# A change to a kernel

A Trainium2 kernel in Tile for eight cores. Each change is traced through the code before it is run; then its result is given, and at the end why.

## The inputs

From the reference program:

~~~python
D_MODEL = 1024
BATCH = 1
SEQ = 512
DEPTH = 2
CHUNK = 64
Q_BLOCK = 128
HEAD_DIM = 64
D_MIX = D_MODEL
A_HEADS = 6
A_LEFT_CHUNKS = 8
A_REL_MAX = 128
A_NUM_REL = CHUNK + A_REL_MAX
B_HEADS = 5
IDX_HEADS = 8
IDX_DIM = 32
TOPK_MAX = 256
C_HEADS = 5
C_Q_RANK = 384
C_KV_RANK = 256
C_NOPE = 64
C_ROPE = 32
C_V = 64
D_FF = 2816
ROPE_THETA = 10000.0
EPS = 1e-6
NEG = -1e30
A_W = A_HEADS * HEAD_DIM
B_W = B_HEADS * HEAD_DIM
C_W = C_HEADS * C_V
IN_SIZES = (A_W, A_W, A_W, B_W, B_W, B_W, IDX_HEADS * IDX_DIM, IDX_DIM, IDX_HEADS,
            C_Q_RANK, C_KV_RANK, C_ROPE)
D_IN = 3 * A_W + 3 * B_W + IDX_HEADS * IDX_DIM + IDX_DIM + IDX_HEADS + C_Q_RANK + C_KV_RANK + C_ROPE
kernel_name = "hybrid_streaming_chunkattn_dsa_mla_macaron"
_drawn_inputs = setup_float32
def setup_float32(seed: int = 0) -> dict:
    key = jax.random.key(0)
    ks = jax.random.split(key, 20)
    f32 = jnp.float32
    def nrm(k, shape, scale):
        return jax.random.normal(k, shape, f32) * scale
    def gain(k, n):
        return 1.0 + 0.02 * jax.random.normal(k, (DEPTH, n), f32)
    return {
        "x": jax.random.normal(ks[0], (BATCH, SEQ, D_MODEL), f32),
        "ffn1_norm": gain(ks[1], D_MODEL),
        "ffn1_w_gate": nrm(ks[2], (DEPTH, D_MODEL, D_FF), D_MODEL ** -0.5),
        "ffn1_w_up": nrm(ks[3], (DEPTH, D_MODEL, D_FF), D_MODEL ** -0.5),
        "ffn1_w_down": nrm(ks[4], (DEPTH, D_FF, D_MODEL), D_FF ** -0.5),
        "mix_norm": gain(ks[5], D_MODEL),
        "w_in": nrm(ks[6], (DEPTH, D_MODEL, D_IN), D_MODEL ** -0.5),
        "a_rel_bias": nrm(ks[7], (DEPTH, A_HEADS, A_NUM_REL), 0.1),
        "c_q_norm": gain(ks[8], C_Q_RANK),
        "c_kv_norm": gain(ks[9], C_KV_RANK),
        "c_w_uq": nrm(ks[10], (DEPTH, C_Q_RANK, C_HEADS * (C_NOPE + C_ROPE)), C_Q_RANK ** -0.5),
        "c_w_ukv": nrm(ks[11], (DEPTH, C_KV_RANK, C_HEADS * (C_NOPE + C_V)), C_KV_RANK ** -0.5),
        "w_out": nrm(ks[12], (DEPTH, D_MIX, D_MODEL), D_MIX ** -0.5),
        "ffn2_norm": gain(ks[13], D_MODEL),
        "ffn2_w_gate": nrm(ks[14], (DEPTH, D_MODEL, D_FF), D_MODEL ** -0.5),
        "ffn2_w_up": nrm(ks[15], (DEPTH, D_MODEL, D_FF), D_MODEL ** -0.5),
        "ffn2_w_down": nrm(ks[16], (DEPTH, D_FF, D_MODEL), D_FF ** -0.5),
        "final_norm": 1.0 + 0.02 * jax.random.normal(ks[17], (D_MODEL,), f32),
    }
def setup_float32(seed=0):
    import zlib
    import numpy as np
    out = dict(_drawn_inputs(seed))
    spreads = {}
    factors = {'ffn1_norm': 3.369,
     'mix_norm': 3.299,
     'a_rel_bias': 5.274,
     'c_q_norm': 8.0,
     'c_kv_norm': 8.0,
     'ffn2_norm': 4.291,
     'final_norm': 2.871}
    for name, (base, spread) in spreads.items():
        noise = np.random.default_rng([zlib.crc32(name.encode()), seed]).standard_normal(out[name].shape)
        drawn = base * np.exp(spread * noise) if base else spread * noise
        out[name] = __import__('jax').numpy.asarray(drawn.astype(out[name].dtype))
    for name, factor in factors.items():
        out[name] = (out[name] * factor).astype(out[name].dtype)
    return out
def setup_inputs():
    return {k: jnp.asarray(v).astype(jnp.bfloat16) for k, v in setup_float32(0).items()}
~~~

## The kernel

This version passes the check below.

~~~python
import numpy as np
import ml_dtypes
import concourse.bass as bass
from concourse import mybir
F16 = mybir.dt.float16
F32 = mybir.dt.float32
BF = mybir.dt.bfloat16
ACT = mybir.ActivationFunctionType
ALU = mybir.AluOpType
AX = mybir.AxisListType
PSUM = bass.MemoryType.PSUM
G8 = [list(range(8))]
ALL = ("core_a", "core_b", "hbm")
EPS = 1e-6
NSTEP = 19
def input_shard_spec():
    return {
        "x": (None, ALL, None),
        "ffn1_w_gate": (None, None, ALL),
        "ffn1_w_up": (None, None, ALL),
        "ffn1_w_down": (None, ALL, None),
        "ffn2_w_gate": (None, None, ALL),
        "ffn2_w_up": (None, None, ALL),
        "ffn2_w_down": (None, ALL, None),
    }
def _tables():
    bf = ml_dtypes.bfloat16
    t = {}
    pos = np.arange(512, dtype=np.float32)
    def rope_tab(d):
        inv = np.float32(10000.0) ** (-np.arange(0, d, 2, dtype=np.float32) / np.float32(d))
        ang = (pos[:, None] * inv[None, :]).astype(np.float32)
        rows = np.arange(128) % d % (d // 2)
        return np.cos(ang)[:, rows].T, np.sin(ang)[:, rows].T
    c64, s64 = rope_tab(64)
    c32, s32 = rope_tab(32)
    tab = np.stack([c64, s64, c32, s32], 1).astype(np.float32)
    t["rope"] = np.ascontiguousarray(tab.reshape(128, 4, 8, 64).transpose(2, 0, 1, 3))
    def rperm(d):
        m = np.zeros((128, 128), np.float32)
        h = d // 2
        for o in range(128):
            i = o % d
            if i < h:
                m[o + h, o] = -1.0
            else:
                m[o - h, o] = 1.0
        return m
    i64 = np.eye(64, dtype=np.float32)
    ii = np.concatenate([i64, i64], 0)
    t["cf"] = np.concatenate([rperm(64), rperm(32), ii, np.ones((128, 128), np.float32)], 1)
    jj = np.zeros((128, 128), np.float32)
    jj[:64, :64] = i64[::-1]
    jj[64:, 64:] = i64[::-1]
    two = np.zeros((128, 128), np.float32)
    two[:64, :64] = i64
    two[:64, 64:] = i64
    msel = np.zeros((128, 256), np.float32)
    msel[0, :] = 1.0
    msel[0, :64] = 0.0
    t["cb"] = np.concatenate([np.eye(128, dtype=np.float32), jj, two, np.ones((128, 128), np.float32), msel], 1).astype(bf)
    t["p2"] = np.ascontiguousarray(np.broadcast_to(2.0 ** -np.arange(1, NSTEP + 2), (64, NSTEP + 1))).astype(np.float32)
    t["ch"] = np.eye(128, dtype=np.float32).astype(np.float16)
    mask = np.where((np.arange(512) // 64)[None, :] <= np.arange(8)[:, None], 0.0, -1e30)
    t["mask"] = np.ascontiguousarray(np.broadcast_to(mask[:, None, :], (8, 128, 512))).astype(bf)
    m = np.zeros((8, 192, 576), np.float32)
    for r in range(8):
        tt = np.arange(576)
        rel = 64 * r + 63 - tt
        m[r, np.clip(rel, -63, 128) + 63, tt] = 1.0
    t["toep"] = np.ascontiguousarray(m.reshape(8, 2, 96, 576).transpose(0, 2, 1, 3)).astype(bf)
    return t
def kernel(tc, ins, outs):
    nc = tc.nc
    V, S, P, GP = nc.vector, nc.scalar, nc.tensor, nc.gpsimd
    tabs = {k: nc.inline_tensor(v, name="tab_" + k) for k, v in _tables().items()}
    from contextlib import ExitStack
    with ExitStack() as es:
        cpool = es.enter_context(tc.tile_pool(name="const", bufs=1))
        wpool = es.enter_context(tc.tile_pool(name="ffw", bufs=2))
        apool = es.enter_context(tc.tile_pool(name="atw", bufs=1))
        spool = es.enter_context(tc.tile_pool(name="sb", bufs=1))
        tpool = es.enter_context(tc.tile_pool(name="tmp", bufs=1))
        t2pool = es.enter_context(tc.tile_pool(name="tmp2", bufs=2))
        fpool = es.enter_context(tc.tile_pool(name="tmpf", bufs=5))
        ps = es.enter_context(tc.tile_pool(name="ps", bufs=6, space=PSUM))
        pm = es.enter_context(tc.tile_pool(name="pm", bufs=2, space=PSUM))
        def acc():
            return ps.tile([128, 512], F32, name="acc")
        def sm():
            return pm.tile([128, 512], F32, name="sm")
        pid = nc.sync.partition_id()
        xtok = spool.tile([64, 1024], BF, name="tok")
        nc.sync.dma_start(out=xtok[:], in_=ins["x"][0])
        cb = cpool.tile([128, 768], BF, name="cb")
        nc.sync.dma_start(out=cb[:], in_=tabs["cb"][:, :])
        idb, jjb, twob, oneb = (cb[:, i * 128:(i + 1) * 128] for i in range(4))
        msel = cb[:, 512:768]
        gst = cpool.tile([66, 128], BF, name="gst")
        goff = {}
        row = 0
        for nm in ("ffn1_norm", "mix_norm", "ffn2_norm", "c_q_norm", "c_kv_norm", "final_norm"):
            src = ins[nm]
            if nm == "final_norm":
                v = src[:].rearrange("(t p) -> t p", p=128)
            else:
                v = src[:, :].rearrange("l (t p) -> (l t) p", p=128)
            n = v.shape[0]
            nc.sync.dma_start(out=gst[row:row + n, :], in_=v)
            goff[nm] = (row, n // 2 if nm != "final_norm" else n)
            row += n
        cf = cpool.tile([128, 448], F32, name="cf")
        nc.sync.dma_start(out=cf[:], in_=tabs["cf"][:, :])
        r64, r32, ii2, onef = cf[:, 0:128], cf[:, 128:256], cf[:, 256:320], cf[:, 320:448]
        idh = cpool.tile([128, 128], F16, name="idh")
        nc.sync.dma_start(out=idh[:], in_=tabs["ch"][:, :])
        ffw, attw = {}, {}
        pend = []
        issued = []
        DEP = mybir.DependencyInfo(mybir.DependencyClass.Sync, mybir.DependencyReason.DATA)
        OUTST = 3
        def later(out, in_):
            pend.append((out, in_))
        def pump(n, after=None):
            for i in range(min(n, len(pend))):
                out, in_ = pend.pop(0)
                d = nc.sync.dma_start(out=out, in_=in_)
                if after is not None and i == 0:
                    tc.add_manual_dep(d.ins, after.ins.name, DEP, reason="prefetch window")
                if len(issued) >= OUTST:
                    tc.add_manual_dep(d.ins, issued[-OUTST].ins.name, DEP, reason="few prefetches in flight")
                issued.append(d)
        def plan_ffn(l, which):
            g = wpool.tile([128, 8, 352], BF, name="wg")
            u = wpool.tile([128, 8, 352], BF, name="wu")
            d = wpool.tile([128, 3, 1024], BF, name="wd")
            wg_, wu_ = ins[which + "_w_gate"], ins[which + "_w_up"]
            for h in range(2):
                for t, w_ in ((g, wg_), (u, wu_)):
                    later(t[:, h * 4:(h + 1) * 4, :], w_[l, h * 512:(h + 1) * 512].rearrange("(k p) f -> p k f", p=128))
            wdn = ins[which + "_w_down"][l]
            later(d[:, 0:2, :], wdn[0:256, :].rearrange("(k p) f -> p k f", p=128))
            later(d[0:96, 2, :], wdn[256:352, :])
            ffw[l, which] = (g, u, d)
        def plan_att(l):
            wt = apool.tile([128, 8, 3080], BF, name="win")
            for c0, c1 in ((1152, 3080), (0, 1152)):
                for k in range(8):
                    later(wt[:, k, c0:c1], ins["w_in"][l, k * 128:(k + 1) * 128, c0:c1])
            w = [wt[:, k, :] for k in range(8)]
            uq = apool.tile([128, 3, 480], BF, name="uq")
            ukv = apool.tile([128, 2, 640], BF, name="ukv")
            later(uq[:], ins["c_w_uq"][l].rearrange("(k p) f -> p k f", p=128))
            later(ukv[:], ins["c_w_ukv"][l].rearrange("(k p) f -> p k f", p=128))
            attw[l] = [w, wt, uq, ukv]
        def plan_wo(l):
            wo = apool.tile([128, 8, 1024], BF, name="wo")
            for t in range(0, 8, 2):
                later(wo[:, t:t + 2, :], ins["w_out"][l, t * 128:(t + 2) * 128].rearrange("(k p) f -> p k f", p=128))
            attw[l].append(wo)
        def repl_att(l):
            w, wt, uq, ukv = attw[l]
            wrep = apool.tile([128, 8, 2, 4, 32], BF, name="wrep")
            uqn = apool.tile([128, 3, 5, 64], BF, name="uqn")
            ukn = apool.tile([128, 2, 5, 64], BF, name="ukn")
            uqr = apool.tile([128, 3, 5, 4, 32], BF, name="uqr")
            for i, c in ((0, 2368), (1, 3048)):
                GP.tensor_copy(wrep[:, :, i, :, :], wt[:, :, c:c + 32].unsqueeze(2).to_broadcast([128, 8, 4, 32]))
            GP.tensor_copy(ukn[:], ukv[:].rearrange("p k (h c) -> p k h c", c=128)[:, :, :, 0:64])
            uqv = uq[:].rearrange("p k (h c) -> p k h c", c=96)
            GP.tensor_copy(uqn[:], uqv[:, :, :, 0:64])
            for k in range(3):
                GP.tensor_copy(uqr[:, k], uqv[:, k, :, 64:96].unsqueeze(2).to_broadcast([128, 5, 4, 32]))
            attw[l] = [w, wrep, uqn, uqr, ukn, ukv]
        plan_ffn(0, "ffn1")
        pump(6)
        ropet = cpool.tile([128, 4, 64], F32, name="ropet")
        nc.sync.dma_start(out=ropet[:], in_=tabs["rope"][bass.ds(pid, 1)].rearrange("o p a b -> (o p) a b"))
        maskt = cpool.tile([128, 512], BF, name="maskt")
        nc.sync.dma_start(out=maskt[:], in_=tabs["mask"][bass.ds(pid, 1)].rearrange("o p a -> (o p) a"))
        toep = fpool.tile([96, 2, 576], BF, name="f2k")
        nc.sync.dma_start(out=toep[:], in_=tabs["toep"][bass.ds(pid, 1)].rearrange("o p a b -> (o p) a b"))
        brow = cpool.tile([12, 192], BF, name="brow")
        nc.sync.dma_start(out=brow[:], in_=ins["a_rel_bias"][:, :, :].rearrange("l h r -> (l h) r"))
        gps = pm.tile([128, 66], BF, name="sm")
        P.transpose(gps[:], gst[:], idb[0:66, 0:66])
        gains = cpool.tile([128, 66], F32, name="gains")
        V.tensor_copy(gains[:], gps[:])
        def gain(nm, l):
            r0, n = goff[nm]
            return gains[:, r0 + l * n: r0 + (l + 1) * n]
        xps = pm.tile([128, 8, 64], BF, name="sm")
        for k in range(8):
            P.transpose(xps[:, k, :], xtok[:, k * 128:(k + 1) * 128], idb[0:64, 0:64])
        xT = spool.tile([128, 8, 64], F32, name="xT")
        V.tensor_copy(xT[:], xps[:])
        mhalf = cpool.tile([64, 1], F32, name="mhalf")
        GP.memset(mhalf[:], -0.5)
        p2 = cpool.tile([64, NSTEP + 1], F32, name="p2")
        nc.sync.dma_start(out=p2[:], in_=tabs["p2"][:, :])
        QD = cpool.tile([128, 2, 8, 128], F16, name="QD")
        GP.memset(QD[:], 0.0)
        QI = cpool.tile([128, 2, 8, 64], F16, name="QI")
        GP.memset(QI[:], 0.0)
        XB = cpool.tile([128, 6, 64], F32, name="XB")
        GP.memset(XB[:], 0.0)
        bps = pm.tile([96, 2, 12], BF, name="sm")
        for i in range(2):
            P.transpose(bps[:, i, :], brow[:, i * 96:(i + 1) * 96], idb[0:12, 0:12])
        bT = cpool.tile([96, 2, 12], BF, name="bT")
        V.tensor_copy(bT[:], bps[:])
        ev = fpool.tile([12, 576], BF, name="f2k")
        for c0, c1 in ((0, 288), (288, 576)):
            p_ = sm()
            for i in range(2):
                P.matmul(p_[0:12, 0:288], lhsT=bT[:, i, :], rhs=toep[:, i, c0:c1], start=(i == 0), stop=(i == 1))
            V.tensor_copy(ev[:, c0:c1], p_[0:12, 0:288])
        edr = nc.dram_tensor("edr", [12, 576], BF)
        nc.sync.dma_start(out=edr[:, :], in_=ev[:])
        bias = {}
        for l in range(2):
            bt = cpool.tile([128, 3, 512], BF, name=f"bias{l}")
            base = edr[:, :]
            for t in range(3):
                for g in range(2):
                    hrow = l * 6 + 2 * t + g
                    src = bass.AP(base.tensor, hrow * 576, [[1, 64], [1, 512]])
                    nc.sync.dma_start(out=bt[g * 64:(g + 1) * 64, t, :], in_=src)
            GP.tensor_tensor(bt[:], bt[:], maskt[:].unsqueeze(1).to_broadcast([128, 3, 512]), op=ALU.add)
            bias[l] = bt
        def exchange(*jobs):
            with tc.collective(replica_groups=G8, shared_outs=[j[0] for j in jobs], sems=len(jobs)) as cc:
                for (o, i, kw), sem in zip(jobs, cc.sems):
                    inc = cc.remote_dma_broadcast_einops(o, i, remote_sem=sem, **kw)
                    cc.wait_inc(sem, inc, acquire=[o])
        def norm(x, nt, gn, precise):
            D = nt * 128
            hn = max(1, nt // 2)
            sq = fpool.tile([128, nt, 64], F32, name="f2k")
            p_ = sm()
            for k0, k1 in ((0, hn), (hn, nt)):
                S.activation(sq[:, k0:k1, :], x[:, k0:k1, :], ACT.Square)
                for k in range(k0, k1):
                    P.matmul(p_[0:64, 0:1], lhsT=sq[:, k, :], rhs=onef[:, 0:1], start=(k == 0), stop=(k == nt - 1))
            xg = fpool.tile([128, nt, 64], F32, name="f2k")
            for k0, k1 in ((0, hn), (hn, nt)):
                V.tensor_tensor(xg[:, k0:k1, :], x[:, k0:k1, :], gn[:, k0:k1].unsqueeze(2).to_broadcast([128, k1 - k0, 64]), op=ALU.mult)
            v = tpool.tile([64, 1], F32, name="nv")
            V.tensor_scalar(v[:], p_[0:64, 0:1], 1.0 / D, EPS, op0=ALU.mult, op1=ALU.add)
            rs = tpool.tile([64, 1], F32, name="nrs")
            GP.tensor_tensor(rs[:], v[:], mhalf[:], op=ALU.pow)
            dr = tpool.tile([64, 64], F32, name="ndr")
            V.tensor_scalar(dr[:], ii2[0:64, :], rs[:], None, op0=ALU.mult)
            p2_ = sm()
            P.matmul(p2_[:, 0:64], lhsT=onef[0:64, :], rhs=dr[:], start=True, stop=True)
            hi = tpool.tile([128, nt, 64], F16, name=f"nhi{nt}")
            lo = tpool.tile([128, nt, 64], F16, name=f"nlo{nt}") if precise else None
            for k0, k1 in ((0, hn), (hn, nt)):
                rb = p2_[:, 0:64].unsqueeze(1).to_broadcast([128, k1 - k0, 64])
                if not precise:
                    V.tensor_tensor(hi[:, k0:k1, :], xg[:, k0:k1, :], rb, op=ALU.mult)
                    continue
                V.tensor_tensor(xg[:, k0:k1, :], xg[:, k0:k1, :], rb, op=ALU.mult)
                S.copy(hi[:, k0:k1, :], xg[:, k0:k1, :])
                V.tensor_tensor(lo[:, k0:k1, :], xg[:, k0:k1, :], hi[:, k0:k1, :], op=ALU.subtract)
            return hi, lo
        def ffn(l, which, precise, npre=0):
            wg, wu, wd = ffw[l, which]
            parts = norm(xT[:], 8, gain(which + "_norm", l), precise)
            parts = [p_ for p_ in parts if p_ is not None]
            HT = []
            jobs = []
            for i, p_ in enumerate(parts):
                big = spool.tile([128, 2, 8, 256], F16, name=f"b{i}")
                for h in range(2):
                    t = big[:, h]
                    HT.append(t)
                    jobs.append((t, p_[:, h * 4:(h + 1) * 4, :].rearrange("p a b -> p (a b)"), dict(repeat="R p c -> S p R c")))
            exchange(*jobs)
            np_ = len(parts)
            G = [acc() for _ in range(3)]
            U = [acc() for _ in range(3)]
            MS = (128, 128, 96)
            for i in range(np_):
                for h in range(2):
                    ht = HT[2 * i + h].rearrange("p r (k t) -> p r k t", k=4)
                    for f in range(3):
                        for w, o in ((wg, G[f]), (wu, U[f])):
                            for k in range(4):
                                mm1 = P.matmul(o[0:MS[f], :], lhsT=w[:, h * 4 + k, f * 128:f * 128 + MS[f]], rhs=ht[:, :, k, :],
                                         start=(i == 0 and h == 0 and k == 0), stop=(i == np_ - 1 and h == 1 and k == 3))
                                if npre:
                                    pump(npre, mm1)
                                    npre = 0
            acts = []
            for f in range(3):
                M = MS[f]
                th = fpool.tile([128, 512], F32, name="f2k")
                S.activation(th[0:M, :], G[f][0:M, :], ACT.Tanh, scale=0.5)
                a1 = fpool.tile([128, 512], F32, name="f2k")
                V.scalar_tensor_tensor(a1[0:M, :], th[0:M, :], 1.0, G[f][0:M, :], op0=ALU.add, op1=ALU.mult)
                hi = spool.tile([128, 512], F16, name=f"ah{f}")
                if precise:
                    a2 = fpool.tile([128, 512], F32, name="f2k")
                    V.tensor_tensor(a2[0:M, :], a1[0:M, :], U[f][0:M, :], op=ALU.mult)
                    S.copy(hi[0:M, :], a2[0:M, :])
                    lo = spool.tile([128, 512], F16, name=f"al{f}")
                    V.tensor_tensor(lo[0:M, :], a2[0:M, :], hi[0:M, :], op=ALU.subtract)
                    acts.append((hi, lo))
                else:
                    V.tensor_tensor(hi[0:M, :], a1[0:M, :], U[f][0:M, :], op=ALU.mult)
                    acts.append((hi,))
            yp = [spool.tile([128, 2, 8, 256], F16, name=f"b{2 + i}") for i in range(np_)]
            yr = [spool.tile([128, 2, 8, 256], F16, name=f"b{i}") for i in range(np_)]
            for dt in range(8):
                y = acc()
                n = 0
                for f in range(3):
                    for a in acts[f]:
                        P.matmul(y[:], lhsT=wd[0:MS[f], f, dt * 128:(dt + 1) * 128], rhs=a[0:MS[f], :],
                                 start=(n == 0), stop=(n == 3 * np_ - 1))
                        n += 1
                h, k = dt // 4, dt % 4
                yv = y[:].rearrange("p (r t) -> p r t", r=8)
                dst = yp[0][:, h, :, k * 64:(k + 1) * 64]
                if dt % 2 == 0 or precise:
                    S.copy(dst, yv)
                else:
                    V.tensor_copy(dst, yv)
                if precise:
                    V.tensor_tensor(yp[1][:, h, :, k * 64:(k + 1) * 64], yv, dst, op=ALU.subtract)
            jobs = []
            for h in range(2):
                for i in range(np_):
                    jobs.append((yr[i][:, h], yp[i][:, h], dict(rearrange="R p S c -> S p R c")))
            exchange(*jobs)
            for h in range(2):
                y = sm()
                n = 0
                for i in range(np_):
                    for r in range(8):
                        P.matmul(y[:, 0:256], lhsT=idh[:], rhs=yr[i][:, h, r, :], start=(n == 0), stop=(n == 8 * np_ - 1))
                        n += 1
                xv = xT[:, h * 4:(h + 1) * 4, :].rearrange("p a b -> p (a b)")
                V.scalar_tensor_tensor(xv, y[:, 0:256], 0.25, xv, op0=ALU.mult, op1=ALU.add)
        def attn(l, precise, npre):
            w, wrep, uqn, uqr, ukn, ukv = attw[l]
            hs = [p_ for p_ in norm(xT[:], 8, gain("mix_norm", l), precise) if p_ is not None]
            nh = len(hs)
            def proj(out, col):
                n = 0
                for p_ in hs:
                    for k in range(8):
                        P.matmul(out, lhsT=col(w[k]) if not isinstance(col, int) else wrep[:, k, col].rearrange("p a b -> p (a b)"), rhs=p_[:, k, :], start=(n == 0), stop=(n == 8 * nh - 1))
                        n += 1
            def cols(a, n=128):
                return lambda t: t[:, a:a + n]
            def rot(x, nt, rm, ci, precise_out):
                p_ = sm()
                for a in range(0, nt, 8):
                    b_ = min(nt, a + 8)
                    P.matmul(p_[:, a * 64:b_ * 64], lhsT=rm, rhs=x[:, a:b_, :], start=True, stop=True)
                t1 = fpool.tile([128, 8, 64], F32, name="f2k")
                cb_ = ropet[:, ci, :].unsqueeze(1).to_broadcast([128, nt, 64])
                sb_ = ropet[:, ci + 1, :].unsqueeze(1).to_broadcast([128, nt, 64])
                GP.tensor_tensor(t1[:, 0:nt, :], x, cb_, op=ALU.mult)
                t2 = fpool.tile([128, 8, 64], F32, name="f2k")
                V.tensor_tensor(t2[:, 0:nt, :], p_[:, 0:nt * 64].rearrange("p (a b) -> p a b", b=64), sb_, op=ALU.mult)
                return t1, t2
            pI = sm()
            proj(pI[:, 0:64], cols(2112))
            proj(pI[:, 64:128], cols(2240))
            proj(pI[:, 128:192], 0)
            proj(pI[:, 192:256], 1)
            xi = fpool.tile([128, 4, 64], F32, name="f2k")
            S.copy(xi[:], pI[:, 0:256].rearrange("p (a b) -> p a b", b=64))
            t1, t2 = rot(xi[:], 4, r32, 2, precise)
            ri = fpool.tile([128, 4, 64], F32, name="f2k")
            V.tensor_tensor(ri[:], t1[:, 0:4, :], t2[:, 0:4, :], op=ALU.add)
            rh = tpool.tile([128, 2, 4, 64], F16, name="rh")
            S.copy(rh[:, 0], ri[:])
            NI = 2 if precise else 1
            if precise:
                V.tensor_tensor(rh[:, 1], ri[:], rh[:, 0], op=ALU.subtract)
            ksrc = spool.tile([128, 3, 64], F16, name="ksrc")
            V.tensor_copy(ksrc[:, 0:NI, :], rh[:, 0:NI, 2, :])
            V.tensor_copy(ksrc[:, 2, :], rh[:, 0, 3, :])
            if precise:
                V.tensor_copy(ksrc[64:96, 2, :], rh[64:96, 1, 3, :])
            for j in range(4):
                sl = slice(32 * j, 32 * j + 32)
                for q_ in range(NI):
                    (V if q_ else GP).tensor_copy(QI[sl, q_, j::4, :], rh[sl, q_, 0:2, :])
            KX = spool.tile([128, 3072], F16, name="b2")
            KI = KX[:, 0:1536].rearrange("p (r a b) -> p r a b", r=8, a=3)
            KR = KI[:, :, 2, :]
            KL = KX[:, 1536:3072].rearrange("p (r b) -> p r b", r=8)
            if not precise:
                V.tensor_copy(ksrc[:, 1, :], rh[:, 0, 2, :])
            exchange((KX[:, 0:1536].rearrange("p (r b) -> p r b", r=8), ksrc[:].rearrange("p a b -> p (a b)"), dict(repeat="R p c -> S p R c")))
            pw = sm()
            for g in range(2):
                n = 0
                for p_ in hs:
                    for k in range(8):
                        P.matmul(pw[64 * g:64 * g + 64, 0:8], lhsT=p_[:, k, :], rhs=w[k][:, 2400:2408],
                                 start=(n == 0), stop=(n == 8 * nh - 1))
                        n += 1
            iw = tpool.tile([128, 4], F32, name="iw")
            V.tensor_copy(iw[0:64, :], pw[0:64, 0:8:2])
            V.tensor_copy(iw[64:128, :], pw[64:128, 1:8:2])
            Dw = tpool.tile([128, 4, 64], F32, name="Dw")
            for p4 in range(4):
                V.tensor_scalar(Dw[:, p4, :], ii2, iw[:, p4:p4 + 1], None, op0=ALU.mult)
            kts = spool.tile([128, 8, 64], F16, name="kts")
            pA = sm()
            for i in range(6):
                proj(pA[:, i * 64:(i + 1) * 64], cols(i * 128))
            pAv = pA[:, 0:384].rearrange("p (a b) -> p a b", b=64)
            S.copy(kts[:, 0:3, :], pAv[:, 3:6, :])
            for g in range(2):
                sl = slice(64 * g, 64 * g + 64)
                S.activation(QD[sl, 0, 0:3, 64 * g:64 * g + 64], pAv[sl, 0:3, :], ACT.Copy, scale=0.125)
            vs = spool.tile([64, 1024], F16, name="tok")
            for c0, wc, n_ in ((0, 768, 384), (384, 1792, 320)):
                pv = sm()
                for k in range(8):
                    P.matmul(pv[0:64, 0:n_], lhsT=hs[0][:, k, :], rhs=w[k][:, wc:wc + n_], start=(k == 0), stop=(k == 7))
                S.copy(vs[:, c0:c0 + n_], pv[0:64, 0:n_])
            KT = spool.tile([128, 4096], F16, name="b1")
            KTa = KT[:, 0:1536].rearrange("p (r b) -> p r b", r=8)
            KTb = KT[:, 1536:4096].rearrange("p (r b) -> p r b", r=8)
            KTav = KTa.rearrange("p r (t k) -> p r t k", k=64)
            KTbv = KTb.rearrange("p r (t k) -> p r t k", k=64)
            VT = spool.tile([128, 4, 1024], F16, name="b0")
            exchange((KTa, kts[:, 0:3, :].rearrange("p a b -> p (a b)"), dict(repeat="R p c -> S p R c")),
                     (VT[:, :, 0:704], vs[:, 0:704], dict(repeat="R (a b) c -> S (R a) b c", sizes=dict(a=16, b=4))))
            pS = acc()
            for p4 in range(4):
                pd = acc()
                terms = [(0, 0), (1, 0), (0, 1)] if precise else [(0, 0)]
                for n, (qa, ka) in enumerate(terms):
                    P.matmul(pd[:], lhsT=QI[:, qa, 2 * p4:2 * p4 + 2, :], rhs=KI[:, :, ka, :], start=(n == 0), stop=(n == len(terms) - 1))
                rlu = fpool.tile([128, 512], F32, name="f2k")
                S.activation(rlu[:], pd[:], ACT.Relu)
                P.matmul(pS[0:64, :], lhsT=Dw[:, p4, :], rhs=rlu[:], start=(p4 == 0), stop=(p4 == 3))
            sS = tpool.tile([64, 512], F32, name="sS")
            rmx = tpool.tile([64, 1], F32, name="rmx")
            rmn = tpool.tile([64, 1], F32, name="rmn")
            V.tensor_reduce(rmx[:], pS[0:64, :], axis=AX.X, op=ALU.max)
            V.tensor_reduce(rmn[:], pS[0:64, :], axis=AX.X, op=ALU.min)
            V.tensor_tensor(sS[:], pS[0:64, :], maskt[0:64, :], op=ALU.add)
            rng = tpool.tile([64, 1], F32, name="rng")
            V.tensor_tensor(rng[:], rmx[:], rmn[:], op=ALU.subtract)
            steps = tpool.tile([64, NSTEP + 1], F32, name="steps")
            V.tensor_scalar(steps[:], p2[:], rng[:], None, op0=ALU.mult)
            thr = tpool.tile([64, NSTEP + 1], F32, name="thr")
            junk = tpool.tile([64, 512], BF, name="junk")
            cnt = tpool.tile([64, 1], F32, name="cnt")
            ge = tpool.tile([64, 1], F32, name="ge")
            V.tensor_tensor(thr[:, 0:1], rmn[:], steps[:, 0:1], op=ALU.add)
            for i in range(NSTEP):
                c_ = thr[:, i:i + 1]
                V.tensor_scalar(junk[:], sS[:], c_, 0.0, op0=ALU.is_ge, op1=ALU.add, accum_out=cnt[:])
                last = i == NSTEP - 1
                V.tensor_scalar(ge[:], cnt[:], 127.5, steps[:, i:i + 1], op0=ALU.is_ge, op1=ALU.mult)
                V.scalar_tensor_tensor(thr[:, i + 1:i + 2], ge[:], c_, steps[:, i:i + 1] if last else steps[:, i + 1:i + 2],
                                       op0=ALU.add, op1=ALU.subtract)
            mB = tpool.tile([64, 512], BF, name="mB")
            V.tensor_scalar(mB[:], sS[:], thr[:, NSTEP:NSTEP + 1], -1e30, op0=ALU.is_lt, op1=ALU.mult)
            pC = sm()
            for i in range(2):
                proj(pC[:, i * 64:(i + 1) * 64], cols(2792 + i * 128))
            for i in range(3):
                proj(pC[:, (2 + i) * 64:(3 + i) * 64], cols(2408 + i * 128))
            xc = tpool.tile([128, 5, 64], F32, name="xc")
            S.copy(xc[:], pC[:, 0:320].rearrange("p (a b) -> p a b", b=64))
            ckv = [p_ for p_ in norm(xc[:, 0:2, :], 2, gain("c_kv_norm", l), precise) if p_ is not None]
            cq = [p_ for p_ in norm(xc[:, 2:5, :], 3, gain("c_q_norm", l), precise) if p_ is not None]
            pB = sm()
            for i, (a, n_) in enumerate(((1152, 128), (1280, 128), (1408, 64), (1472, 128), (1600, 128), (1728, 64))):
                proj(pB[0:n_, i * 64:(i + 1) * 64], cols(a, n_))
            pBv = pB[:, 0:384].rearrange("p (a b) -> p a b", b=64)
            S.activation(XB[:, 0:2, :], pBv[:, 0:2, :], ACT.Copy, scale=0.125)
            S.activation(XB[0:64, 2, :], pBv[0:64, 2, :], ACT.Copy, scale=0.125)
            S.copy(XB[:, 3:5, :], pBv[:, 3:5, :])
            S.copy(XB[0:64, 5, :], pBv[0:64, 5, :])
            t1, t2 = rot(XB[:], 6, r64, 0, False)
            for g in range(2):
                sl = slice(64 * g, 64 * g + 64)
                nt = 3 if g == 0 else 2
                V.tensor_tensor(QD[sl, 0, 3:3 + nt, 64 * g:64 * g + 64], t1[sl, 0:nt, :], t2[sl, 0:nt, :], op=ALU.add)
                V.tensor_tensor(kts[sl, 3:3 + nt, :], t1[sl, 3:3 + nt, :], t2[sl, 3:3 + nt, :], op=ALU.add)
            pK = sm()
            def cproj(out, nk, col, parts):
                n = 0
                for p_ in parts:
                    for k in range(nk):
                        P.matmul(out, lhsT=col(k), rhs=p_[:, k, :], start=(n == 0), stop=(n == len(parts) * nk - 1))
                        n += 1
            def hd(wt, h0, n_):
                return lambda k: wt[:, k, h0:h0 + n_, :].rearrange("p h c -> p (h c)")
            cproj(pK[64:128, 0:64], 2, hd(ukn, 0, 1), ckv)
            cproj(pK[:, 64:128], 2, hd(ukn, 1, 2), ckv)
            cproj(pK[:, 128:192], 2, hd(ukn, 3, 2), ckv)
            pKv = pK[:, 0:192].rearrange("p (a b) -> p a b", b=64)
            S.copy(kts[64:128, 5, :], pKv[64:128, 0, :])
            S.copy(kts[:, 6:8, :], pKv[:, 1:3, :])
            if precise:
                klo = spool.tile([128, 3, 64], F16, name="klo")
                GP.memset(klo[0:64, 0, :], 0.0)
                V.tensor_tensor(klo[64:128, 0, :], pKv[64:128, 0, :], kts[64:128, 5, :], op=ALU.subtract)
                V.tensor_tensor(klo[:, 1:3, :], pKv[:, 1:3, :], kts[:, 6:8, :], op=ALU.subtract)
            pv = sm()
            for k in range(2):
                P.matmul(pv[0:64, 0:320], lhsT=ckv[0][:, k, :],
                         rhs=ukv[:, k, :].rearrange("p (h c) -> p h c", c=128)[:, :, 64:128], start=(k == 0), stop=(k == 1))
            vc = spool.tile([64, 320], F16, name="vc")
            S.copy(vc[:], pv[0:64, 0:320])
            jobs = [(KTb, kts[:, 3:8, :].rearrange("p a b -> p (a b)"), dict(repeat="R p c -> S p R c"))]
            if precise:
                jobs.append((KL, klo[:].rearrange("p a b -> p (a b)"), dict(repeat="R p c -> S p R c")))
                KLv = KL.rearrange("p r (t k) -> p r t k", k=64)
            jobs.append((VT[:, :, 704:1024], vc[:], dict(repeat="R (a b) c -> S (R a) b c", sizes=dict(a=16, b=4))))
            exchange(*jobs)
            sc = 96.0 ** -0.5
            pQ = sm()
            cproj(pQ[64:128, 0:64], 3, hd(uqn, 0, 1), cq)
            cproj(pQ[:, 64:128], 3, hd(uqn, 1, 2), cq)
            cproj(pQ[:, 128:192], 3, hd(uqn, 3, 2), cq)
            for g in range(2):
                sl = slice(64 * g, 64 * g + 64)
                t0 = 0 if g == 1 else 1
                src = pQ[sl, t0 * 64:192].rearrange("p (a b) -> p a b", b=64)
                dst = QD[sl, 0, 5 + t0:8, 64 * g:64 * g + 64]
                if precise:
                    qf = fpool.tile([128, 3, 64], F32, name="f2k")
                    S.activation(qf[sl, t0:3, :], src, ACT.Copy, scale=sc)
                    GP.tensor_copy(dst, qf[sl, t0:3, :])
                    GP.tensor_tensor(QD[sl, 1, 5 + t0:8, 64 * g:64 * g + 64], qf[sl, t0:3, :], dst, op=ALU.subtract)
                else:
                    S.activation(dst, src, ACT.Copy, scale=sc)
            pR = sm()
            for h in range(5):
                cproj(pR[:, h * 64:(h + 1) * 64], 3,
                      (lambda h_: lambda k: uqr[:, k, h_].rearrange("p a b -> p (a b)"))(h), cq)
            xr = fpool.tile([128, 5, 64], F32, name="f2k")
            S.activation(xr[:], pR[:, 0:320].rearrange("p (a b) -> p a b", b=64), ACT.Copy, scale=sc)
            t1, t2 = rot(xr[:], 5, r32, 2, precise)
            qr = spool.tile([128, 6, 64], F16, name="qr")
            GP.memset(qr[:, 0, :], 0.0)
            V.tensor_tensor(qr[:, 1:6, :], t1[:, 0:5, :], t2[:, 0:5, :], op=ALU.add)
            KRR = 32
            if precise:
                rr = fpool.tile([128, 5, 64], F32, name="f2k")
                V.tensor_tensor(rr[32:64], t1[32:64, 0:5, :], t2[32:64, 0:5, :], op=ALU.add)
                V.tensor_tensor(qr[32:64, 1:6, :], rr[32:64], qr[32:64, 1:6, :], op=ALU.subtract)
                KRR = 96
            oT = spool.tile([128, 8, 64], F16, name="oT")
            for t in (0, 1, 2, 6, 7, 3, 4, 5):
                s_ = acc()
                mm = []
                if t < 3:
                    mm.append((jjb, bias[l][:, t, :]))
                kt = KTav[:, :, t, :] if t < 3 else KTbv[:, :, t - 3, :]
                mm.append((QD[:, 0, t, :], kt))
                if precise and t >= 5:
                    mm.append((QD[:, 1, t, :], kt))
                    mm.append((QD[:, 0, t, :], KLv[:, :, t - 5, :]))
                if t >= 5:
                    mm.append((qr[0:KRR, 2 * t - 10:2 * t - 8, :], KR[0:KRR, :, :]))
                    mm.append((msel[0:1, 0:128] if t == 5 else msel[0:1, 128:256], maskt[0:1, :]))
                if t in (3, 4):
                    mm.append((twob[0:64, :], mB[:]))
                if t == 5:
                    mm.append((idb[0:64, :], mB[:]))
                for n, (a, b_) in enumerate(mm):
                    mi = P.matmul(s_[:], lhsT=a, rhs=b_, start=(n == 0), stop=(n == len(mm) - 1))
                if t == 6:
                    plan_wo(l)
                    wo = attw[l][-1]
                    plan_ffn(l, "ffn2")
                    pump(10, mi)
                nmx = t2pool.tile([128, 1], F32, name="nmx")
                V.tensor_reduce(nmx[:], s_[:], axis=AX.X, op=ALU.max, negate=True)
                pr = t2pool.tile([128, 512], F16, name="pr")
                den = t2pool.tile([128, 1], F32, name="den")
                S.activation(pr[:], s_[:], ACT.Exp, bias=nmx[:], accum_out=den[:])
                rd = t2pool.tile([128, 1], F32, name="rd")
                V.reciprocal(rd[:], den[:])
                dg = t2pool.tile([128, 128], F16, name="dg")
                V.tensor_scalar(dg[:], idh[:], rd[:], None, op0=ALU.mult)
                pt = acc()
                for b_ in range(4):
                    P.matmul(pt[:, b_ * 128:(b_ + 1) * 128], lhsT=pr[:, b_::4], rhs=dg[:], start=True, stop=True)
                pts = t2pool.tile([128, 4, 128], F16, name="pts")
                S.copy(pts[:], pt[:].rearrange("p (a b) -> p a b", b=128))
                po = sm()
                for g in range(2):
                    for b_ in range(4):
                        P.matmul(po[64 * g:64 * g + 64, 0:64], lhsT=VT[:, b_, (2 * t + g) * 64:(2 * t + g + 1) * 64],
                                 rhs=pts[:, b_, 64 * g:64 * g + 64], start=(b_ == 0), stop=(b_ == 3))
                S.copy(oT[:, t, :], po[:, 0:64])
            pO = acc()
            for dt in range(8):
                for t in range(8):
                    P.matmul(pO[:, dt * 64:(dt + 1) * 64], lhsT=wo[:, t, dt * 128:(dt + 1) * 128], rhs=oT[:, t, :],
                             start=(t == 0), stop=(t == 7))
            V.tensor_tensor(xT[:], xT[:], pO[:].rearrange("p (a b) -> p a b", b=64), op=ALU.add)
        plan_att(0)
        ffn(0, "ffn1", True, 18)
        repl_att(0)
        attn(0, True, 0)
        plan_ffn(1, "ffn1")
        plan_att(1)
        ffn(0, "ffn2", False, 12)
        ffn(1, "ffn1", False, 18)
        repl_att(1)
        attn(1, False, 0)
        ffn(1, "ffn2", False)
        yh, _ = norm(xT[:], 8, gain("final_norm", 0), False)
        yt = pm.tile([64, 8, 128], F16, name="sm")
        for k in range(8):
            P.transpose(yt[:, k, :], yh[:, k, :], idh[:])
        yo = spool.tile([64, 1024], BF, name="tok")
        V.tensor_copy(yo[:], yt[:].rearrange("p a b -> p (a b)"))
        YO = spool.tile([128, 4, 1024], BF, name="b3")
        exchange((YO[:], yo[:], dict(repeat="R (a b) c -> S (R a) b c", sizes=dict(a=16, b=4))))
        nc.sync.dma_start(out=outs[0][0].rearrange("(p b) c -> p b c", b=4), in_=YO[:])
~~~

## The check

Each version is built for the chip and then run in the instruction-level simulator with its race detector on. The run must end, and the outputs must be finite and agree with the reference within bounds. A version can fail by a data race, a semaphore race, a deadlock, NaN or inf, wrong values, a read of memory that it has not written, or a refusal by the build. The simulator fills memory that was never written with NaN and refuses most reads of bytes that still belong to an earlier tile. Tile gives a tile its slot at its first write; tiles of one tag take their slots in the order in which the code first writes them, while other ready work may be reordered; a deadlock over slots is found when the kernel is built. The race detector takes semaphore waits and drains, with what follows from them, as order. Queue order serves between TensorE's matmuls and transposes, except in the row-tile case below; on another engine it does not order a compute instruction's write after an earlier compute instruction's read, whatever the distance. It also counts as data races, when nothing orders them, two engines on one PSUM bank and 32-partition quadrant, reads included; two matmuls from different row tiles of one tiling mode into one bank and quadrant; and two Pool instructions in which different Q7 cores both read or both write the same 16 partitions, the cores being counted from each operand's start partition. A wait on an engine's compute instruction covers its earlier compute instructions. Most reads of SBUF or PSUM bytes last written under another tensor's name are refused, padding included.

## Change 1, to the kernel above

~~~diff
--- before.py
+++ after.py
@@ -82,6 +82,7 @@
         spool = es.enter_context(tc.tile_pool(name="sb", bufs=1))
         tpool = es.enter_context(tc.tile_pool(name="tmp", bufs=1))
         t2pool = es.enter_context(tc.tile_pool(name="tmp2", bufs=2))
+        t3pool = es.enter_context(tc.tile_pool(name="tmp3", bufs=3))
         fpool = es.enter_context(tc.tile_pool(name="tmpf", bufs=5))
         ps = es.enter_context(tc.tile_pool(name="ps", bufs=6, space=PSUM))
         pm = es.enter_context(tc.tile_pool(name="pm", bufs=2, space=PSUM))
@@ -125,7 +126,7 @@
             for i in range(min(n, len(pend))):
                 out, in_ = pend.pop(0)
                 d = nc.sync.dma_start(out=out, in_=in_)
-                if after is not None and i == 0:
+                if after is not None:
                     tc.add_manual_dep(d.ins, after.ins.name, DEP, reason="prefetch window")
                 if len(issued) >= OUTST:
                     tc.add_manual_dep(d.ins, issued[-OUTST].ins.name, DEP, reason="few prefetches in flight")
@@ -204,30 +205,32 @@
         GP.memset(QI[:], 0.0)
         XB = cpool.tile([128, 6, 64], F32, name="XB")
         GP.memset(XB[:], 0.0)
-        bps = pm.tile([96, 2, 12], BF, name="sm")
-        for i in range(2):
-            P.transpose(bps[:, i, :], brow[:, i * 96:(i + 1) * 96], idb[0:12, 0:12])
-        bT = cpool.tile([96, 2, 12], BF, name="bT")
-        V.tensor_copy(bT[:], bps[:])
-        ev = fpool.tile([12, 576], BF, name="f2k")
-        for c0, c1 in ((0, 288), (288, 576)):
-            p_ = sm()
+        def build_bias():
+            bps = pm.tile([96, 2, 12], BF, name="sm")
             for i in range(2):
-                P.matmul(p_[0:12, 0:288], lhsT=bT[:, i, :], rhs=toep[:, i, c0:c1], start=(i == 0), stop=(i == 1))
-            V.tensor_copy(ev[:, c0:c1], p_[0:12, 0:288])
-        edr = nc.dram_tensor("edr", [12, 576], BF)
-        nc.sync.dma_start(out=edr[:, :], in_=ev[:])
-        bias = {}
-        for l in range(2):
-            bt = cpool.tile([128, 3, 512], BF, name=f"bias{l}")
-            base = edr[:, :]
-            for t in range(3):
-                for g in range(2):
-                    hrow = l * 6 + 2 * t + g
-                    src = bass.AP(base.tensor, hrow * 576, [[1, 64], [1, 512]])
-                    nc.sync.dma_start(out=bt[g * 64:(g + 1) * 64, t, :], in_=src)
-            GP.tensor_tensor(bt[:], bt[:], maskt[:].unsqueeze(1).to_broadcast([128, 3, 512]), op=ALU.add)
-            bias[l] = bt
+                P.transpose(bps[:, i, :], brow[:, i * 96:(i + 1) * 96], idb[0:12, 0:12])
+            bT = cpool.tile([96, 2, 12], BF, name="bT")
+            V.tensor_copy(bT[:], bps[:])
+            ev = fpool.tile([12, 576], BF, name="f2k")
+            for c0, c1 in ((0, 288), (288, 576)):
+                p_ = sm()
+                for i in range(2):
+                    P.matmul(p_[0:12, 0:288], lhsT=bT[:, i, :], rhs=toep[:, i, c0:c1], start=(i == 0), stop=(i == 1))
+                V.tensor_copy(ev[:, c0:c1], p_[0:12, 0:288])
+            edr = nc.dram_tensor("edr", [12, 576], BF)
+            nc.sync.dma_start(out=edr[:, :], in_=ev[:])
+            bias = {}
+            for l in range(2):
+                bt = cpool.tile([128, 3, 512], BF, name=f"bias{l}")
+                base = edr[:, :]
+                for t in range(3):
+                    for g in range(2):
+                        hrow = l * 6 + 2 * t + g
+                        src = bass.AP(base.tensor, hrow * 576, [[1, 64], [1, 512]])
+                        nc.sync.dma_start(out=bt[g * 64:(g + 1) * 64, t, :], in_=src)
+                GP.tensor_tensor(bt[:], bt[:], maskt[:].unsqueeze(1).to_broadcast([128, 3, 512]), op=ALU.add)
+                bias[l] = bt
+            return bias
         def exchange(*jobs):
             with tc.collective(replica_groups=G8, shared_outs=[j[0] for j in jobs], sems=len(jobs)) as cc:
                 for (o, i, kw), sem in zip(jobs, cc.sems):
@@ -421,6 +424,49 @@
             for g in range(2):
                 sl = slice(64 * g, 64 * g + 64)
                 S.activation(QD[sl, 0, 0:3, 64 * g:64 * g + 64], pAv[sl, 0:3, :], ACT.Copy, scale=0.125)
+            pS = acc()
+            pds = []
+            terms = [(0, 0), (1, 0), (0, 1)] if precise else [(0, 0)]
+            for p4 in range(4):
+                pd = acc()
+                for n, (qa, ka) in enumerate(terms):
+                    P.matmul(pd[:], lhsT=QI[:, qa, 2 * p4:2 * p4 + 2, :], rhs=KI[:, :, ka, :], start=(n == 0), stop=(n == len(terms) - 1))
+                pds.append(pd)
+            for p4 in range(4):
+                rlu = fpool.tile([128, 512], F32, name="f2k")
+                S.activation(rlu[:], pds[p4][:], ACT.Relu)
+                P.matmul(pS[0:64, :], lhsT=Dw[:, p4, :], rhs=rlu[:], start=(p4 == 0), stop=(p4 == 3))
+            sS = tpool.tile([64, 512], F32, name="sS")
+            rmx = tpool.tile([64, 1], F32, name="rmx")
+            lo_ = tpool.tile([64, NSTEP + 1], F32, name="lo_")
+            b_ = tpool.tile([64, NSTEP + 1], F32, name="b_")
+            g_ = tpool.tile([64, NSTEP + 1], F32, name="g_")
+            V.tensor_reduce(rmx[:], pS[0:64, :], axis=AX.X, op=ALU.max)
+            V.tensor_reduce(lo_[:, 0:1], pS[0:64, :], axis=AX.X, op=ALU.min)
+            V.tensor_tensor(sS[:], pS[0:64, :], maskt[0:64, :], op=ALU.add)
+            rng = tpool.tile([64, 1], F32, name="rng")
+            V.tensor_tensor(rng[:], rmx[:], lo_[:, 0:1], op=ALU.subtract)
+            st = tpool.tile([64, NSTEP + 1], F32, name="steps")
+            V.tensor_scalar(st[:], p2[:], rng[:], None, op0=ALU.mult)
+            mB = tpool.tile([64, 512], BF, name="mB")
+            junk = mB
+            cnt = tpool.tile([64, NSTEP], F32, name="cnt")
+            def col(t, i):
+                return t[:, i:i + 1]
+            for i in range(NSTEP):
+                base, off = (col(lo_, 0), col(st, 0)) if i == 0 else (col(b_, i), col(g_, i - 1))
+                V.scalar_tensor_tensor(junk[:], sS[:], base, off.to_broadcast([64, 512]), op0=ALU.subtract, op1=ALU.is_ge,
+                                       accum_out=col(cnt, i))
+                if i + 1 < NSTEP:
+                    if i == 0:
+                        GP.tensor_scalar(col(b_, 1), col(lo_, 0), col(st, 1), None, op0=ALU.add)
+                    else:
+                        GP.tensor_scalar(col(b_, i + 1), col(lo_, i - 1), col(g_, i - 1), col(st, i + 1), op0=ALU.add, op1=ALU.add)
+                if i > 0:
+                    GP.tensor_scalar(col(lo_, i), col(lo_, i - 1), col(g_, i - 1), None, op0=ALU.add)
+                V.tensor_scalar(col(g_, i), col(cnt, i), 127.5, col(st, i), op0=ALU.is_ge, op1=ALU.mult)
+            V.tensor_tensor(col(lo_, NSTEP), col(lo_, NSTEP - 1), col(g_, NSTEP - 1), op=ALU.add)
+            V.tensor_scalar(mB[:], sS[:], col(lo_, NSTEP), -1e30, op0=ALU.is_lt, op1=ALU.mult)
             vs = spool.tile([64, 1024], F16, name="tok")
             for c0, wc, n_ in ((0, 768, 384), (384, 1792, 320)):
                 pv = sm()
@@ -435,39 +481,6 @@
             VT = spool.tile([128, 4, 1024], F16, name="b0")
             exchange((KTa, kts[:, 0:3, :].rearrange("p a b -> p (a b)"), dict(repeat="R p c -> S p R c")),
                      (VT[:, :, 0:704], vs[:, 0:704], dict(repeat="R (a b) c -> S (R a) b c", sizes=dict(a=16, b=4))))
-            pS = acc()
-            for p4 in range(4):
-                pd = acc()
-                terms = [(0, 0), (1, 0), (0, 1)] if precise else [(0, 0)]
-                for n, (qa, ka) in enumerate(terms):
-                    P.matmul(pd[:], lhsT=QI[:, qa, 2 * p4:2 * p4 + 2, :], rhs=KI[:, :, ka, :], start=(n == 0), stop=(n == len(terms) - 1))
-                rlu = fpool.tile([128, 512], F32, name="f2k")
-                S.activation(rlu[:], pd[:], ACT.Relu)
-                P.matmul(pS[0:64, :], lhsT=Dw[:, p4, :], rhs=rlu[:], start=(p4 == 0), stop=(p4 == 3))
-            sS = tpool.tile([64, 512], F32, name="sS")
-            rmx = tpool.tile([64, 1], F32, name="rmx")
-            rmn = tpool.tile([64, 1], F32, name="rmn")
-            V.tensor_reduce(rmx[:], pS[0:64, :], axis=AX.X, op=ALU.max)
-            V.tensor_reduce(rmn[:], pS[0:64, :], axis=AX.X, op=ALU.min)
-            V.tensor_tensor(sS[:], pS[0:64, :], maskt[0:64, :], op=ALU.add)
-            rng = tpool.tile([64, 1], F32, name="rng")
-            V.tensor_tensor(rng[:], rmx[:], rmn[:], op=ALU.subtract)
-            steps = tpool.tile([64, NSTEP + 1], F32, name="steps")
-            V.tensor_scalar(steps[:], p2[:], rng[:], None, op0=ALU.mult)
-            thr = tpool.tile([64, NSTEP + 1], F32, name="thr")
-            junk = tpool.tile([64, 512], BF, name="junk")
-            cnt = tpool.tile([64, 1], F32, name="cnt")
-            ge = tpool.tile([64, 1], F32, name="ge")
-            V.tensor_tensor(thr[:, 0:1], rmn[:], steps[:, 0:1], op=ALU.add)
-            for i in range(NSTEP):
-                c_ = thr[:, i:i + 1]
-                V.tensor_scalar(junk[:], sS[:], c_, 0.0, op0=ALU.is_ge, op1=ALU.add, accum_out=cnt[:])
-                last = i == NSTEP - 1
-                V.tensor_scalar(ge[:], cnt[:], 127.5, steps[:, i:i + 1], op0=ALU.is_ge, op1=ALU.mult)
-                V.scalar_tensor_tensor(thr[:, i + 1:i + 2], ge[:], c_, steps[:, i:i + 1] if last else steps[:, i + 1:i + 2],
-                                       op0=ALU.add, op1=ALU.subtract)
-            mB = tpool.tile([64, 512], BF, name="mB")
-            V.tensor_scalar(mB[:], sS[:], thr[:, NSTEP:NSTEP + 1], -1e30, op0=ALU.is_lt, op1=ALU.mult)
             pC = sm()
             for i in range(2):
                 proj(pC[:, i * 64:(i + 1) * 64], cols(2792 + i * 128))
@@ -515,13 +528,13 @@
             for k in range(2):
                 P.matmul(pv[0:64, 0:320], lhsT=ckv[0][:, k, :],
                          rhs=ukv[:, k, :].rearrange("p (h c) -> p h c", c=128)[:, :, 64:128], start=(k == 0), stop=(k == 1))
-            vc = spool.tile([64, 320], F16, name="vc")
-            S.copy(vc[:], pv[0:64, 0:320])
+            vc = vs[:, 704:1024]
+            S.copy(vc, pv[0:64, 0:320])
             jobs = [(KTb, kts[:, 3:8, :].rearrange("p a b -> p (a b)"), dict(repeat="R p c -> S p R c"))]
             if precise:
                 jobs.append((KL, klo[:].rearrange("p a b -> p (a b)"), dict(repeat="R p c -> S p R c")))
                 KLv = KL.rearrange("p r (t k) -> p r t k", k=64)
-            jobs.append((VT[:, :, 704:1024], vc[:], dict(repeat="R (a b) c -> S (R a) b c", sizes=dict(a=16, b=4))))
+            jobs.append((VT[:, :, 704:1024], vc, dict(repeat="R (a b) c -> S (R a) b c", sizes=dict(a=16, b=4))))
             exchange(*jobs)
             sc = 96.0 ** -0.5
             pQ = sm()
@@ -557,7 +570,7 @@
                 V.tensor_tensor(qr[32:64, 1:6, :], rr[32:64], qr[32:64, 1:6, :], op=ALU.subtract)
                 KRR = 96
             oT = spool.tile([128, 8, 64], F16, name="oT")
-            for t in (0, 1, 2, 6, 7, 3, 4, 5):
+            def scores(t):
                 s_ = acc()
                 mm = []
                 if t < 3:
@@ -578,29 +591,42 @@
                     mi = P.matmul(s_[:], lhsT=a, rhs=b_, start=(n == 0), stop=(n == len(mm) - 1))
                 if t == 6:
                     plan_wo(l)
-                    wo = attw[l][-1]
                     plan_ffn(l, "ffn2")
                     pump(10, mi)
-                nmx = t2pool.tile([128, 1], F32, name="nmx")
+                nmx = t3pool.tile([128, 1], F32, name="nmx")
                 V.tensor_reduce(nmx[:], s_[:], axis=AX.X, op=ALU.max, negate=True)
                 pr = t2pool.tile([128, 512], F16, name="pr")
-                den = t2pool.tile([128, 1], F32, name="den")
+                den = t3pool.tile([128, 1], F32, name="den")
                 S.activation(pr[:], s_[:], ACT.Exp, bias=nmx[:], accum_out=den[:])
-                rd = t2pool.tile([128, 1], F32, name="rd")
+                rd = t3pool.tile([128, 1], F32, name="rd")
                 V.reciprocal(rd[:], den[:])
-                dg = t2pool.tile([128, 128], F16, name="dg")
+                dg = t3pool.tile([128, 128], F16, name="dg")
                 V.tensor_scalar(dg[:], idh[:], rd[:], None, op0=ALU.mult)
+                return pr, dg
+            def transp(pr, dg):
                 pt = acc()
                 for b_ in range(4):
                     P.matmul(pt[:, b_ * 128:(b_ + 1) * 128], lhsT=pr[:, b_::4], rhs=dg[:], start=True, stop=True)
-                pts = t2pool.tile([128, 4, 128], F16, name="pts")
+                pts = t3pool.tile([128, 4, 128], F16, name="pts")
                 S.copy(pts[:], pt[:].rearrange("p (a b) -> p a b", b=128))
+                return pts
+            def values(t, pts):
                 po = sm()
                 for g in range(2):
                     for b_ in range(4):
                         P.matmul(po[64 * g:64 * g + 64, 0:64], lhsT=VT[:, b_, (2 * t + g) * 64:(2 * t + g + 1) * 64],
                                  rhs=pts[:, b_, 64 * g:64 * g + 64], start=(b_ == 0), stop=(b_ == 3))
                 S.copy(oT[:, t, :], po[:, 0:64])
+            order = (0, 1, 2, 6, 7, 3, 4, 5)
+            sc_, pt_ = {}, {}
+            for i in range(len(order) + 3):
+                if i < len(order):
+                    sc_[i] = scores(order[i])
+                if 0 <= i - 2 < len(order):
+                    pt_[i - 2] = transp(*sc_.pop(i - 2))
+                if 0 <= i - 3 < len(order):
+                    values(order[i - 3], pt_.pop(i - 3))
+            wo = attw[l][-1]
             pO = acc()
             for dt in range(8):
                 for t in range(8):
@@ -609,6 +635,7 @@
             V.tensor_tensor(xT[:], xT[:], pO[:].rearrange("p (a b) -> p a b", b=64), op=ALU.add)
         plan_att(0)
         ffn(0, "ffn1", True, 18)
+        bias = build_bias()
         repl_att(0)
         attn(0, True, 0)
         plan_ffn(1, "ffn1")
~~~

### Trace

1. The diff, hunk by hunk.
 - New pool `t3pool`, three slots a tag.
 - `pump`: the manual edge to `after` now goes on every DMA of the call.
 - The bias preparation becomes `build_bias()`: `bps`, `bT`, `ev`, `edr`, `bias{l}`; it reads `brow` and `toep`.
 - The index scores and threshold search move above `vs` and exchange 2, with new tiles `lo_`, `b_`, `g_`, a wider `cnt`, and `junk = mB`.
 - The old search is deleted (`rmn`, `thr`, `ge`, `junk`).
 - `vc` becomes `vs[:, 704:1024]`.
 - The head loop is split into `scores`, `transp`, `values`, staggered by 2 and 3; `nmx`, `den`, `rd`, `dg`, `pts` move to `t3pool`, `pr` stays at two slots.
 - `bias = build_bias()` is called after the first `ffn`.

2. Space. Is there growth? Removed, unpadded: `vc` 640, `rmn` 4, `thr` 80, `junk` 1024, `ge` 4, together 1752 bytes per partition. Added: `lo_`, `b_`, `g_` 240; `cnt` from 4 to 76, 72; one more slot for `nmx`, `den`, `rd`, `dg`, `pts`, 4+4+4+256+1024 = 1292. Together 1604. With each rounded up to 32 bytes it is 1824 removed against 1728 added. Either way the need falls, so space closes.

3. `pump`. In `ffn(0,"ffn1")`, `plan_att(0)` queued 16+2 = 18 transfers and `pump(18, mm1)` makes all of them wait for the first gate matmul. Does that matmul wait for any of them? It reads `wg`, loaded by the earlier `pump(6)`, and the exchanged `HT`. No cycle. In `ffn(0,"ffn2")` the list is 6+18 = 24; 12 go, covering all six of ffn1's. The other 12 go in `ffn(1,"ffn1")`. At t == 6, 4+6 = 10 are queued and 10 go; they depend on that head's score matmul, which needs neither `wo` nor ffn2 weights. The `issued[-OUTST]` edges point backward. Closed.

4. `toep` lies in the `f2k` tag of five slots and is now read only after the first `ffn`. Can the other four starve? Tile allocates from a free pool, so `toep` pins one slot. `norm` needs `sq` and `xg`, each freed inside it. The activation loop writes th, a1, a2 three times: th ends at a1, a1 at a2, a2 at `lo`. First trip uses three slots, the second's th takes the fourth or a freed one, and the last is alike. None of these waits for `build_bias`. Then `ev` takes a slot and `toep` is released by its matmuls. No cycle.

5. `build_bias` operands. `brow`, `maskt` and `idb` are `cpool` tiles loaded before. The `sm` order is ffn's tiles, then `bps` and two `p_`, each evacuated by `V.tensor_copy`. `edr` is written by DMA and read through `base.tensor`, the same tensor under the same name. The outer `bias` is bound before `attn` runs, so the closure in `scores` finds it. The `GP.tensor_tensor` beside `repl_att`'s copies has all operands starting at partition 0, so each core keeps its own 16 partitions.

6. Hoisted scores. Who writes the inputs? `QI`, `Dw` and `KX` (by exchange 1) are all written above the new place. PSUM: `pd` 0 to 3 and `pS` are five live `acc` tiles of six. First writes come as pd0..pd3, then `pS`. pd0 is read by the Relu without needing anything later. The `rlu` tiles need at most four `f2k` slots, and `toep` is gone by then. Each bank goes from TensorE to one reader through Tile's dependencies. Closed.

7. Search arithmetic. st_i = rng·2^-(i+1).
 - i = 0 compares sS − lo_0 ≥ st_0; g_0 is st_0 or 0; Pool writes b_1 = lo_0 + st_1.
 - i = 1 tests sS − b_1 ≥ g_0, which is the threshold lo_0 + g_0 + st_1. Pool writes b_2 = lo_0 + g_0 + st_2 and lo_1 = lo_0 + g_0.
 - i = 9 tests b_9 + g_8 = lo_8 + st_9 + g_8 = lo_9 + st_9, as wanted.
 - i = 18 writes no b_19; lo_18 = lo_17 + g_17. Then lo_19 = lo_18 + g_18.
 The old ending, ge + c − step, also yields the lower bound. A masked sS of -1e30 stays below every nonnegative offset. On core 0 there are 64 admitted keys, the count never reaches 127.5, and lo stays at the minimum, so no admitted key is dropped. Rounding of the subtraction moves only elements at the edge of a 2^-19 interval.

8. Operands of the search. `scalar_tensor_tensor` takes (in0 op0 scalar) op1 in1, as `(th + 1) * G` in the same code shows. `sS` and the stride-0 `off` are both in SBUF from partition 0, so the two-input quadrant hazard does not arise. `cnt` is F32, and `junk` in BF holds 0 and 1. Does the accumulator output add the compare results? The old `tensor_scalar` named `op1=ALU.add`; here op1 is the comparison. The Trainium skill speaks of accumulator outputs without naming this instruction's reduction. The printed lines leave that open; addition is the only reading under which `cnt` means anything. This is a remaining risk, not a finding. Pool's `tensor_scalar` takes F32 SBUF columns as pointer scalars of one dtype, which touches no PSUM.

9. Reads before writes: the column b_{i+1} is written at trip i, g_{i-1} at trip i−1, lo_{i-1} at trip i−1 (lo_0 by the reduce). Vector and Pool cross through separate columns, and Tile sets the waits. That matters, since the Trainium skill's Vector page warns that DRAIN does not order a same-engine read after a write. `mB` as junk is wholly rewritten by the last `V.tensor_scalar` before any matmul reads it. Names: `b_` is now a tile in `attn`, and the loops using `b_` are inside `scores`, `transp`, `values` and `rot`, hence local. `col` is a parameter inside `proj` and `cproj`. No clash.

10. `vs` columns. Exchange 2 sends `vs[:, 0:704]`; the later copy fills 704:1024, which is 320 wide, and exchange 3 sends exactly those. No overlap, and every byte sent is written under `vs`. The `tok` slot is held until exchange 3, with no other `tok` tile wanted before the next layer. Closed.

11. Staggered heads. Trip 0 is scores(0); trip 2 is scores(2), transp(0); trip 3 is scores(6), transp(1), values(0); trip 9 is transp(5), values(7) by `order` indices 7 and 6; trip 10 is values(5). All eight heads pass each stage. Suspicion: `pr` has two slots, and the third `pr` is written by Exp in trip 2 before `transp(0)` in code. Does this lock? The third Exp waits for the release of pr_0, that is, for the four matmuls of transp(0). Those need pr_0, dg_0 and a `pt` slot. In tag order `pt` follows s_2, whose matmul needs no `pr`. `acc` holds at most s_0, s_1, s_2 and pt_0, four of six. The Exp is not among transp(0)'s inputs, and other ready work may be placed before it. The same holds at trip 7: pr_7 waits for transp index 5, whose `pt` follows s_7. No cycle.

12. The rest of the stagger. `dg`, with three slots, at trip 3: dg_3 needs dg_0, read by transp(0), already placed. `pts`: pts_3 needs values(0), with earlier code order. `sm` holds `po` tiles alone, each evacuated. `nmx`, `den`, `rd` end inside `scores`. Score matmuls keep their order within a bank. `wo = attw[l][-1]` is read after the loop, where `plan_wo` has appended it. Closed.

13. Weighing. No fault was found. The riskiest change is the third `pr` written before its slot's reader in code, closed by transp(0) being free of Exp(2). Next are the long hold of `toep`, closed by the free pool with four slots left, and the accumulate form of `scalar_tensor_tensor`, which the text leaves open. The forecast is a pass.

Verdict before the run: it passes the check (chance of passing: 77 in 100).

### Result

The version passed the check.

## Why change 1 passed

A near version was refused by the build:

~~~text
ValueError: Not enough space for pool "tmpf" with 11.25 kb per partition, max_allocated=0 in MemoryType.SB. There was 8.90625 kb per partition left
Pool allocated at kernel.py:98
~~~

From that version to this one (the hunks that bear on the fault; one other is left out):

~~~diff
--- before.py
+++ after.py
@@ -449,5 +449,6 @@
             st = tpool.tile([64, NSTEP + 1], F32, name="steps")
             V.tensor_scalar(st[:], p2[:], rng[:], None, op0=ALU.mult)
-            junk = tpool.tile([64, 512], BF, name="junk")
+            mB = tpool.tile([64, 512], BF, name="mB")
+            junk = mB
             cnt = tpool.tile([64, NSTEP], F32, name="cnt")
             def col(t, i):
@@ -466,5 +467,4 @@
                 V.tensor_scalar(col(g_, i), col(cnt, i), 127.5, col(st, i), op0=ALU.is_ge, op1=ALU.mult)
             V.tensor_tensor(col(lo_, NSTEP), col(lo_, NSTEP - 1), col(g_, NSTEP - 1), op=ALU.add)
-            mB = tpool.tile([64, 512], BF, name="mB")
             V.tensor_scalar(mB[:], sS[:], col(lo_, NSTEP), -1e30, op0=ALU.is_lt, op1=ALU.mult)
             vs = spool.tile([64, 1024], F16, name="tok")
@@ -529,11 +529,11 @@
                 P.matmul(pv[0:64, 0:320], lhsT=ckv[0][:, k, :],
                          rhs=ukv[:, k, :].rearrange("p (h c) -> p h c", c=128)[:, :, 64:128], start=(k == 0), stop=(k == 1))
-            vc = spool.tile([64, 320], F16, name="vc")
-            S.copy(vc[:], pv[0:64, 0:320])
+            vc = vs[:, 704:1024]
+            S.copy(vc, pv[0:64, 0:320])
             jobs = [(KTb, kts[:, 3:8, :].rearrange("p a b -> p (a b)"), dict(repeat="R p c -> S p R c"))]
             if precise:
                 jobs.append((KL, klo[:].rearrange("p a b -> p (a b)"), dict(repeat="R p c -> S p R c")))
                 KLv = KL.rearrange("p r (t k) -> p r t k", k=64)
-            jobs.append((VT[:, :, 704:1024], vc[:], dict(repeat="R (a b) c -> S (R a) b c", sizes=dict(a=16, b=4))))
+            jobs.append((VT[:, :, 704:1024], vc, dict(repeat="R (a b) c -> S (R a) b c", sizes=dict(a=16, b=4))))
             exchange(*jobs)
             sc = 96.0 ** -0.5
@@ -596,5 +596,5 @@
                 nmx = t3pool.tile([128, 1], F32, name="nmx")
                 V.tensor_reduce(nmx[:], s_[:], axis=AX.X, op=ALU.max, negate=True)
-                pr = t3pool.tile([128, 512], F16, name="pr")
+                pr = t2pool.tile([128, 512], F16, name="pr")
                 den = t3pool.tile([128, 1], F32, name="den")
                 S.activation(pr[:], s_[:], ACT.Exp, bias=nmx[:], accum_out=den[:])
~~~

The easiest place to break was SBUF space, because the head loop gains a third slot for `nmx`, `den`, `rd`, `dg` and `pts`: 4+4+4+256+1024 = 1292 bytes a partition.

Three choices pay for it: `junk = mB` (a 1024-byte tile gone), `vc = vs[:, 704:1024]` (640 bytes gone), and `pr` left at two slots in `t2pool` (1024 bytes not added).

The near version has none of them. Its `junk`, its `vc` tile and its third `pr` slot add 1024 + 640 + 1024 = 2688 bytes. The message says that "tmpf" needs 11.25 kb, which is five slots of 2304 bytes set by `toep`, with 8.90625 kb left: 11520 − 9120 = 2400 bytes short. So the version that passed fits with 288 bytes to spare, and restoring any one of the three would not fit (not run). The rule is that the pools together must fit the partition; it comes from the message. This count takes the one hunk left out, which is not printed, to change no size.

The savings are also safe. `mB` is fully rewritten by the last `V.tensor_scalar`, columns 704:1024 of `vs` are outside `vs[:, 0:704]`, and the third `pr` waits only for the first `transp`, which needs nothing from the third Exp.

On a chip. No chip run of this version is shown, and a pass in the simulator leaves that open.

The trace in hindsight. The forecast was right. Step 2 decided it: its sums, 1752 against 1604 unpadded and 1824 against 1728 padded, hold on recount, so the need falls by 96 bytes padded. Step 13 ranked the `pr` reuse as riskiest, while the near version broke on space.

Step 11 is false in "trip 9 is transp(5), values(7) by `order` indices 7 and 6": index 6 of `order` is 4, so it is values(4). The schedule conclusion stands, since every head still passes each stage.

The pass settles step 8's doubt, in the simulator: the accumulator output of the compare form gives usable counts. It also settles the slot doubts of steps 4 and 11 for the build.

To carry over. When pipelining adds slots to several tags in a nearly full SBUF, total every added slot and every removed tile in bytes per partition, then check that each tile reused to pay for them is rewritten, or disjoint, before its next reader.
